# A change to a kernel

A Trainium2 kernel in Tile. Each change is traced through the code before it is run; then its result is given, and at the end why.

## The inputs

From the reference program:

~~~python
D_MODEL = 1024
BATCH = 1
SEQ = 256
DEPTH = 2
NORM_EPS = 1e-6
GLA_HEADS = 4
GLA_DV = D_MODEL // 8
GLA_DK = GLA_DV // 2
GLA_LOWRANK = 16
GLA_TAU = 16.0
GLA_CHUNK = 64
NSA_HEADS = 8
NSA_KV_GROUPS = 2
NSA_HEAD_DIM = D_MODEL // 16
CMP_BLOCK = 32
CMP_STRIDE = 16
CMP_HIDDEN = 4 * NSA_HEAD_DIM
SEL_BLOCK = 64
N_SELECT = 8
WINDOW = 512
Q_BLOCK = 128
D_INNER = 2 * D_MODEL
SSM_HEAD_DIM = 64
SSM_HEADS = D_INNER // SSM_HEAD_DIM
SSM_GROUPS = 4
SSM_STATE = 128
CONV_K = 4
SSM_CHUNK = 64
CONV_CH = D_INNER + 2 * SSM_GROUPS * SSM_STATE
FFN_DENSE = ((8 * D_MODEL // 3 + 127) // 128) * 128
N_EXPERTS = 8
TOP_K = 2
FFN_EXPERT = 7 * D_MODEL // 2
N_EVEN = (DEPTH + 1) // 2
N_ODD = DEPTH // 2
HYB_SPLITS = (GLA_HEADS * GLA_DK, GLA_HEADS * GLA_DK, GLA_HEADS * GLA_DV, GLA_LOWRANK, GLA_HEADS * GLA_DV,
              NSA_HEADS * NSA_HEAD_DIM, 6 * NSA_KV_GROUPS * NSA_HEAD_DIM, 3 * NSA_HEADS)
HYB_IN = sum(HYB_SPLITS)
SSM_SPLITS = (D_INNER, CONV_CH, SSM_HEADS)
~~~

The reference program's inputs, by name, type and shape:

~~~text
x: float32 [1, 256, 1024]
c: float32 [1, 1024]
hyb_norm: float32 [1, 1024]
hyb_mod_w: float32 [1, 1024, 3072]
hyb_mod_b: float32 [1, 3072]
hyb_w_in: float32 [1, 1024, 2856]
gla_gk_up: float32 [1, 16, 256]
gla_gk_bias: float32 [1, 256]
gla_out_norm: float32 [1, 128]
nsa_cmp_pe: float32 [1, 2, 32, 64]
nsa_cmp_w1: float32 [1, 2, 2048, 256]
nsa_cmp_w2: float32 [1, 2, 256, 64]
hyb_w_out: float32 [1, 1024, 1024]
dense_norm: float32 [1, 1024]
dense_mod_w: float32 [1, 1024, 3072]
dense_mod_b: float32 [1, 3072]
dense_w_gu: float32 [1, 1024, 5632]
dense_w_down: float32 [1, 2816, 1024]
ssm_norm: float32 [1, 1024]
ssm_mod_w: float32 [1, 1024, 3072]
ssm_mod_b: float32 [1, 3072]
ssm_w_in: float32 [1, 1024, 5152]
ssm_conv_w: float32 [1, 4, 3072]
ssm_conv_b: float32 [1, 3072]
ssm_dt_bias: float32 [1, 32]
ssm_a_log: float32 [1, 32]
ssm_d: float32 [1, 32]
ssm_gate_norm: float32 [1, 2048]
ssm_w_out: float32 [1, 2048, 1024]
moe_norm: float32 [1, 1024]
moe_mod_w: float32 [1, 1024, 3072]
moe_mod_b: float32 [1, 3072]
moe_router: float32 [1, 1024, 8]
moe_w_gu: float32 [1, 8, 1024, 7168]
moe_w_down: float32 [1, 8, 3584, 1024]
final_norm: float32 [1024]
~~~

## The kernel

This version passes the check below. Parts that the changes do not touch are left out, as marked.

~~~python
from contextlib import ExitStack
import numpy as np
import concourse.bass as bass
import concourse.tile as tile
from concourse import mybir
from concourse._compat import with_exitstack
F32 = mybir.dt.float32
BF16 = mybir.dt.bfloat16
F32R = mybir.dt.float32r
I32 = mybir.dt.int32
AF = mybir.ActivationFunctionType
OP = mybir.AluOpType
AX = mybir.AxisListType
D, T, KD = 1024, 256, 8
EPS = 1e-6
NEG = -1e30
FD = 2816
FE = 3584
NE = 8
CHUNKS = (1024, 1024, 1024, 512)
NS = 32
NGS = (3, 2, 3, 2, 3, 2, 3, 2)
NG = max(NGS)
CAP = NG * NS
PLACE_RANK = (0, 4, 1, 5, 2, 6, 3, 7)
MODS = ("hyb", "dense", "ssm", "moe")
# ... lines 27 to 32 left out
_PC_ALL = _PC["gkb"][0]
# ... lines 34 to 40 left out
_CS_EARLY = _CS["gmask"][0]
SSM_ORDER = "m p c p c c c c p c c p c c c c p c c c p p c p c c c p c p c c c c c p c p c p c c p c c p c c c c c c c c t c c c c c c c c c c c"
HYB_ORDER = "c s c k s s S k m u u k 0 g b V S g 1 V b m S u g m V F F S m m F g g m g V m g g g F o g o m g V g o g g g S o"
def _consts():
    i = np.arange(128)
    c = np.zeros((128, _cs_w), np.float32)
    def put(n, a):
        s, w = _CS[n]
        a = np.asarray(a, np.float32)
        c[:a.shape[0], s:s + w] = a.reshape(a.shape[0], w)
# ... lines 51 to 54 left out
    put("iota", np.tile(i, (128, 1)))
    e = np.arange(8)
    put("eprev", np.tile((e[None, :] < e[:, None]).reshape(1, 64), (128, 1)))
    put("prank", np.tile(PLACE_RANK, (128, 1)))
    put("pcap", np.tile(np.array(NGS) * NS, (128, 1)))
# ... lines 60 to 86 left out
def _layout(v):
# ... lines 88 to 90 left out
    def cols(a):
        return a.reshape(-1, 128).T
    def ktile(w, n):
        return w.reshape(w.shape[0] // 128, 128, -1, n).transpose(2, 1, 0, 3)
    def chans(w):
        return ktile(w, 128).reshape(-1, 2, 128, 8, 128).transpose(0, 2, 1, 3, 4)
    pc = np.zeros((128, _pc_w), np.float32)
    def put(n, a):
        s, w = _PC[n]
        pc[:a.shape[0], s:s + w] = a.reshape(a.shape[0], w)
# ... lines 101 to 120 left out
    put("gon", np.tile(f["gla_out_norm"][0], (128, 1)))
# ... lines 122 to 153 left out
def trunk_kernel(ctx: ExitStack, tc: tile.TileContext, d: dict, out: bass.AP):
    nc = tc.nc
    V, S, G, PE = nc.vector, nc.scalar, nc.gpsimd, nc.tensor
    PSUM = bass.MemoryType.PSUM
    act = S.activation
    cst = ctx.enter_context(tc.tile_pool(name="cst", bufs=1))
    raw_p = ctx.enter_context(tc.tile_pool(name="raw", bufs=6))
    sm = ctx.enter_context(tc.tile_pool(name="sm", bufs=2))
    ps_p = ctx.enter_context(tc.tile_pool(name="ps", bufs=2, space=PSUM))
    def pbank(tag):
        return ps_p.tile([128, 512], F32, name=tag, bufs=4 if tag == "pa" else 2)
    x = cst.tile([128, 2, D], F32, name="x")
    cs = cst.tile([128, _CS_EARLY], F32, name="cs")
    pc = cst.tile([128, _PC_ALL], F32, name="pc")
    scb = cst.tile([128, D], F32, name="scb")
# ... lines 169 to 173 left out
    def P(n):
        s, w = _PC[n]
        return pc[:, s:s + w]
    def K(n):
        s, w = _CS[n]
        return cs[:, s:s + w]
    ident = K("ident")
    raws, hls = [(raw_p, 6)], []
    turn = {"raw": 0, "hl": 0}
    def ring(which):
        pools = raws if which == "raw" else hls
        i = turn[which] % sum(n for _, n in pools)
        turn[which] += 1
        for p, n in pools:
            if i < n:
                return p
            i -= n
    def load(ap):
        ap = ap.rearrange("p a b c -> p (a b c)") if len(ap.shape) == 4 else ap.rearrange("p a b -> p (a b)")
        r = ring("raw").tile([128, 2048], F32, name="raw")
        nc.sync.dma_start(r[:, :ap.shape[1]], ap)
        return r[:, :ap.shape[1]]
    hi_last, lo_last = [None], [None]
    def split(r, after=()):
        n = r.shape[1]
        p = ring("hl")
        hi = p.tile([128, 1024], F32R, name="wh")
        lo = p.tile([128, 1024], F32R, name="wl")
        with ExitStack() as ax:
            for i in after.pop(0) if after else ():
                ax.enter_context(tc.issue_after(i.ins))
            hi_last[0] = S.copy(hi[:, :n], r)
            lo_last[0] = V.tensor_sub(lo[:, :n], r, hi[:, :n].bitcast(F32))
        return hi[:, :n], lo[:, :n]
    def halves(ap, after=()):
        r = load(ap)
        n = r.shape[1] // 2
        for j in range(2):
            yield split(r[:, j * n:(j + 1) * n], after)
    def by_k(w, n):
        return [t.rearrange("p (k n) -> p k n", k=n) for t in w]
    def mm3(ps, a, b, start, stop, **kw):
        PE.matmul(ps, a[0], b[0], start=start, stop=False, **kw)
        PE.matmul(ps, a[0], b[1], start=False, stop=False, **kw)
        return PE.matmul(ps, a[1], b[0], start=False, stop=stop, **kw)
    scT = cst.tile([128, 8], F32, name="scT")
    macc = {m: cst.tile([128, 24], F32, name="mac_" + m) for m in MODS}
    junk_p = ctx.enter_context(tc.tile_pool(name="junk", bufs=1))
    def mod_load(m, j0, j1):
        for j in range(j0, j1):
            r = load(d[m + "_mod"][j])
            for q in range(2):
                jk = junk_p.tile([128, D], BF16, name="junk")
                V.scalar_tensor_tensor(jk, r[:, q * D:(q + 1) * D], 1.0, scb, op0=OP.mult, op1=OP.mult,
                                       accum_out=macc[m][:, 2 * j + q:2 * j + q + 1])
    def mod_cols(m, ks=(0, KD)):
        k0, k1 = 2 * ks[0], 2 * ks[1]
        sh, sc = macc[m][:, k0:k1:2], macc[m][:, k0 + 1:k1:2]
        V.tensor_add(macc[m][:, k0:k1], macc[m][:, k0:k1], P(m + "_b")[:, k0:k1])
        V.scalar_tensor_tensor(sc, sc, 1.0, P(m + "_nw")[:, ks[0]:ks[1]], op0=OP.add, op1=OP.mult)
        return sc, sh
    def mod_gate(m, g=None):
        g = cst.tile([128, D], F32, name="gate") if g is None else g
        V.tensor_add(macc[m][:, 16:], macc[m][:, 16:], P(m + "_b")[:, 16:])
        for h in range(2):
            ps = pbank("pc")
            for q in range(4):
                k = 4 * h + q
                PE.matmul(ps[:, q * 128:(q + 1) * 128], macc[m][:, 16 + k:17 + k].to_broadcast([128, 128]), ident,
                          start=True, stop=True)
            S.copy(g[:, h * 512:(h + 1) * 512], ps)
        return g
    def mod_part(m, c, part):
        ps = pbank("pc")
        for e in range(2):
            r = load(d[m + "_modT"][c, e])
            for q in range(4):
                PE.matmul(ps[32 * q:32 * q + 32], scT[:, 4 * e + q:4 * e + q + 1].to_broadcast([128, 32]),
                          r[:, q * 512:(q + 1) * 512], start=e == 0, stop=e == 1)
        S.copy(part, ps)
        return m, c, part
# ... lines 255 to 270 left out
    def rsqrt_(v, shape, pool=None, names=("rsy", "rst")):
        y = (pool or sm).tile(shape, F32, name=names[0])
        t = (pool or sm).tile(shape, F32, name=names[1])
        act(t, v, AF.Ln)
        act(y, t, AF.Exp, scale=-0.5)
        V.tensor_mul(t, y, y)
        V.scalar_tensor_tensor(t, t, -0.5, v, op0=OP.mult, op1=OP.mult)
        V.scalar_tensor_tensor(y, t, 1.5, y, op0=OP.add, op1=OP.mult)
        return y
    def exp_ln_after(ins):
        with tc.issue_after(ins.ins):
            S.preload_act_table_set("natural_log_exp_and_others")
    xss = [cst.tile([128, 1], F32, name=f"xss{i}") for i in range(4)]
    def x_square(b, hf):
        jk = junk_p.tile([128, D], BF16, name="junk")
        return act(jk[:, :512], x[:, b, hf * 512:(hf + 1) * 512], AF.Square, scale=D ** -0.5,
                   accum_out=xss[2 * b + hf])
    def x_rstd(b):
        v, t, y = (sm.tile([128, 1], F32, name=n) for n in ("xv", "rst", "rsy"))
        V.scalar_tensor_tensor(v, xss[2 * b], EPS, xss[2 * b + 1], op0=OP.add, op1=OP.add)
        act(t, v, AF.Ln)
        ex_last[0] = act(y, t, AF.Exp, scale=-0.5)
        V.scalar_tensor_tensor(t, y, v, y, op0=OP.mult, op1=OP.mult)
        rs_last[0] = V.scalar_tensor_tensor(y, t, -3.0, y, op0=OP.add, op1=OP.mult)
        return y
    ax = ctx.enter_context(ExitStack())
    hls.append((ax.enter_context(tc.tile_pool(name="hl", bufs=4)), 4))
    act_p = ax.enter_context(tc.tile_pool(name="act", bufs=1))
    def hpair():
        return (act_p.tile([128, KD, T], F32R, name="hh"), act_p.tile([128, KD, T], F32R, name="hl"))
    def split_act(hi, lo, ps, A=None, B=None, on_act=False):
        if A is None:
            S.copy(hi, ps)
            V.tensor_sub(lo, ps, hi.bitcast(F32))
            return
        act(hi, ps, AF.Identity, bias=B, scale=A)
        f = sm.tile(list(ps.shape), F32, name="hf")
        if on_act:
            act(f, ps, AF.Identity, bias=B, scale=A)
        else:
            V.tensor_scalar(f, ps, A, B, op0=OP.mult, op1=OP.add)
        V.tensor_sub(lo, f, hi.bitcast(F32))
    def x_diag(b, y):
        dg = sm.tile([128, 128], F32, name="dg")
        ins = V.tensor_scalar(dg, ident, y, -0.5, op0=OP.mult, op1=OP.mult)
        return dg, ins
    def norm_T(dg, sink):
        for k in range(KD):
            if k % 2 == 0:
                ps = pbank("pb")
            o_ = (k % 2) * T
            for b in range(2):
                PE.matmul(ps[:, o_ + b * 128:o_ + (b + 1) * 128], x[:, b, k * 128:(k + 1) * 128], dg[b],
                          start=True, stop=True)
            sink(k, ps[:, o_:o_ + T])
    def norm_h(m, dg):
        A, B = mod_cols(m)
        h = hpair()
        norm_T(dg, lambda k, ps: split_act(h[0][:, k], h[1][:, k], ps, A[:, k:k + 1], B[:, k:k + 1], k % 2))
        return h
    def proj_ch(h, w, ps, m=128):
        w3 = by_k(w, KD)
        for k in range(KD):
            mm3(ps, [t[:, k] for t in w3], [h[0][:, k], h[1][:, k]], k == 0, k == KD - 1)
    def proj_pair(h, ap):
        ps = pbank("pb")
        for j, w in enumerate(halves(ap)):
            proj_ch(h, w, ps[:, j * T:(j + 1) * T])
        return ps
    proj_last = [None]
    def proj_first(h, aps, after):
        ws = [by_k(w, KD) for ap in aps for w in halves(ap, after)]
        pss = [pbank("pa") for _ in range(4)]
        for k in range(KD):
            for w, ps in zip(ws, pss):
                proj_last[0] = mm3(ps[:, :T], [t[:, k] for t in w], [h[0][:, k], h[1][:, k]], k == 0, k == KD - 1)
        return pss
    def out_proj(act1, w, pa, first, last, banks=range(4)):
        for i in banks:
            b, hf = divmod(i, 2)
            mm3(pa[i], [t[:, b * 128:(b + 1) * 128] for t in act1],
                [t[:, hf * 512:hf * 512 + 512] for t in w], first, last)
    def out_last(acts, ws, pa, gate, diag=True, then=None):
        dg = []
        rs.clear()
        for i in range(4):
# ... lines 357 to 361 left out
            t = sm.tile([128, 512], F32, name="res", bufs=1)
# ... lines 363 to 374 left out
    def resets(pool, p, n, c, name="resets"):
        t = pool.tile([p, n], BF16, name=name)
        G.memset(t, 1.0)
        G.memset(t.rearrange("p (a b) -> p a b", b=c)[:, :, 0:1], 0.0)
        return t
    def neg_softplus(pool, xt, shape, names=("sp_e", "sp_l", "sp_t")):
        e = pool.tile(shape, F32, name=names[0])
        l = pool.tile(shape, F32, name=names[1])
        V.scalar_tensor_tensor(l, xt, -1.0, xt, op0=OP.mult, op1=OP.min)
        act(e, l, AF.Exp)
        act(l, e, AF.Ln, bias=1.0)
        t = pool.tile(shape, F32, name=names[2])
        V.tensor_scalar(t, e, 1.0, -1.0, op0=OP.add, op1=OP.add)
        V.tensor_sub(e, e, t)
        V.tensor_add(l, l, e)
        return l
# ... lines 391 to 400 left out
    with ExitStack() as hx:
        hp = hx.enter_context(tc.tile_pool(name="hyb", bufs=1))
        hw = hx.enter_context(tc.tile_pool(name="hybw", bufs=2))
        hc = hp.tile([128, _cs_w - _CS_EARLY], F32, name="hc")
        ph = hp.tile([128, _pc_w - _PC_ALL], F32, name="ph")
        def PH(n):
            s, w = _PC[n]
            return ph[:, s - _PC_ALL:s - _PC_ALL + w]
        def KH(n):
            s, w = _CS[n]
            return hc[:, s - _CS_EARLY:s - _CS_EARLY + w]
        xnT = [hp.tile([128, 4, T], F32, name=n) for n in ("mbh", "mbl")]
        def keep(k, ps):
            if k % 2:
                S.copy(xnT[k // 4][:, k % 4], ps)
            else:
                V.tensor_copy(xnT[k // 4][:, k % 4], ps)
# ... lines 418 to 420 left out
        for k in range(KD):
            mod_load("hyb", k, k + 1)
            A, B = mod_cols("hyb", (k, k + 1))
# ... lines 424 to 433 left out
        cmpT = hp.tile([128, 2, T], F32, name="cmpT")
        kT = hp.tile([128, 2, T], F32, name="kT")
        qbT = hp.tile([128, 4, T], F32, name="qbT")
        qa = hp.tile([128, 2, T], F32, name="qa")
        ka = hp.tile([128, 2, T], F32, name="ka")
        f2 = lambda t: t.rearrange("p a b -> p (a b)")
        dsts = [(qa, 0.125), (ka, 1.0)]
        for t, ps in zip((cmpT, kT), pc4):
# ... lines 442 to 444 left out
        vtok = hp.tile([128, 2, 256], F32, name="vtok")
        sig = hp.tile([128, 2, 24], F32, name="sig")
        lrT = hp.tile([16, T], F32, name="lrT")
        va = hp.tile([128, 2, 512], F32, name="va")
        ra = hp.tile([128, 2, 512], F32, name="ra")
        def chan(c):
            ps = pbank("pa")
            for j, w in enumerate(halves(d["w_ch"][c])):
                proj_ch(h, w, ps[:, j * T:(j + 1) * T])
            t, sc = dsts[c]
            act(f2(t), ps, AF.Copy, scale=sc)
# ... lines 456 to 472 left out
        def sm_done(pt, pe):
            for b in range(2):
                S.copy(vtok[:, b], pt[b][:, :256])
                act(sig[:, b], pt[b][:, 256:280], AF.Exp, scale=-1.0)
            V.tensor_scalar(sig, sig, 1.0, None, op0=OP.add)
            V.reciprocal(sig, sig)
            S.copy(lrT, pe[:16, :T])
# ... lines 480 to 483 left out
        kcT = hp.tile([128, 15], F32, name="kcT")
        vcb = hp.tile([128, 4, 128], F32, name="vcb")
        dup = KH("dup").rearrange("p (g m) -> p g m", g=2)
        cw2 = PH("cw2").rearrange("p (a t n) -> p a t n", a=2, t=2)
        blk = hp.tile([128, 16, 2, 16], F32, name="blk")
        G.memset(blk, 0.0)
        def compress(a):
            w1 = [load(d["cw1"][a, e]).rearrange("p (j n) -> p j n", j=8) for e in range(2)]
            pd = pbank("pc")
            for g in range(2):
                PE.matmul(pd[:, g * T:(g + 1) * T], dup[:, g], cmpT[:, a], start=True, stop=True)
                sh = hw.tile([128, T], F32, name="sh")
# ... lines 496 to 508 left out
            part = hw.tile([128, 256], F32, name="sh")
# ... lines 510 to 514 left out
            xs = hw.tile([128, 64], F32, name="gx")
            u = hw.tile([128, 64], F32, name="gu")
# ... lines 517 to 532 left out
            else:
                vc = hw.tile([128, 128], F32, name="vc", bufs=1)
# ... lines 535 to 543 left out
        cpT = hp.tile([128, T], F32, name="cpT")
        def cmp_branch():
# ... lines 546 to 551 left out
            cp = hp.tile([128, 16, 16], F32, name="cp")
# ... lines 553 to 557 left out
            cm = hp.tile([128, 16], F32, name="cm")
# ... lines 559 to 575 left out
        def scores(r):
            pr = [[hw.tile([128, 2, 128 * (q + 1)], F32, name=f"pr{q}{g}") for g in range(2)] for q in range(2)]
            nm = hw.tile([128, 2, 2, 2], F32, name="nm")
            sd = hw.tile([128, 2, 2, 2], F32, name="sd")
# ... lines 580 to 599 left out
        def values(pr, po):
            for a in range(2):
                tT = []
                for g in range(2):
# ... lines 604 to 607 left out
                    tT.append(hw.tile([128, 384], F32, name="tT"))
# ... lines 609 to 615 left out
        def all_scores():
            for r in range(4):
                prs.append(scores(r))
                yield
        def all_values():
            for r in range(4):
                pos_.append(pbank("pa"))
                values(prs[r], pos_[r])
                yield
        def finish():
            for r in range(4):
                PE.matmul(pos_[r][:, :T], vcb[:, r], cpT, start=False, stop=True, skip_group_check=True)
                split_act(mb[0][:, r], mb[1][:, r], pos_[r][:, :T])
                yield
        pa = []
        def out_nsa():
            pa.extend(pbank("pa") for _ in range(4))
            for i in (2, 3):
                for j, w in enumerate(halves(d["w_out"][i])):
                    k = 2 * i + j
                    out_proj((mb[0][:, k - 4], mb[1][:, k - 4]), w, pa, k == 4, False)
                    yield
        ma = []
        def gla():
# ... lines 640 to 644 left out
            gx = hw.tile([128, 512], F32, name="glx", bufs=1)
# ... lines 646 to 650 left out
            cum = hp.tile([128, 8, 64], F32, name="sp_t")
            V.tensor_tensor_scan(f2(cum), resets(hp, 128, 512, 64), gx, 0.0, op0=OP.mult, op1=OP.add)
            eb = hp.tile([128, 2, T], F32, name="eb")
            ex = hp.tile([128, 512], F32, name="sp_e")
            act(f2(eb), f2(cum), AF.Exp, scale=1.0 / 16)
            act(ex, f2(cum), AF.Exp, scale=-1.0 / 16)
            en = hp.tile([128, 8, 64], F32, name="sp_l")
# ... lines 658 to 669 left out
            kt = hp.tile([128, 2, 2, 128], F32, name="kt")
            S.copy(kt.rearrange("p b t n -> p (b t n)"), pkt)
            yield
            st = [None] + [hp.tile([128, 2, 128], F32, name=f"st{n}") for n in range(1, 4)]
# ... lines 674 to 690 left out
            gss = hp.tile([128, 8], F32, name="gss")
            og = ra.rearrange("p b (h v) -> p b h v", h=4)
            for b in range(2):
                bs = slice(b * 128, (b + 1) * 128)
                at = hw.tile([128, 2, 2, 128], F32, name="at", bufs=1)
# ... lines 696 to 702 left out
                for p in range(2):
# ... lines 704 to 707 left out
                    for t in range(2):
# ... lines 709 to 715 left out
                        jk = junk_p.tile([128, D], BF16, name="junk")
# ... lines 717 to 732 left out
        gate = cst.tile([128, D], F32, name="gate")
        def mods():
            for c in (4, 5):
                mod_load("hyb", 2 * c, 2 * c + 2)
                yield
            mod_gate("hyb", gate)
            yield
            for c in range(4):
                if c in (0, 3):
                    mod_load("dense", 2 * c, 2 * c + 2)
                else:
                    mod_sum(*mod_part("dense", c, hw.tile([128, 512], F32, name="at", bufs=1)))
                yield
        def consts():
            nc.sync.dma_start(hc, d["cs"][:, _CS_EARLY:])
            yield
            nc.sync.dma_start(ph, d["pc"][:, _PC_ALL:])
        mb = [hp.tile([128, 4, T], F32R, name=n) for n in ("mbh", "mbl")]
        steps = dict(c=consts(), s=toks(d["w_sm"], sm_done, 16), k=compress(0), u=compress(1), b=cmp_branch(), S=all_scores(),
                     V=all_values(), F=finish(), g=gla(), m=mods(), o=out_nsa())
# ... lines 753 to 761 left out
        dgs, after = out_last([(ma[0][:, k], ma[1][:, k]) for k in range(4)], ws, pa, gate)
        dgs = [g[1] for g in dgs]
    raws.append((ctx.enter_context(tc.tile_pool(name="raw2", bufs=3, side="right")), 3))
    late = ctx.enter_context(tc.tile_pool(name="late", bufs=1, side="right"))
    px = ctx.enter_context(ExitStack())
    part_p = px.enter_context(tc.tile_pool(name="part", bufs=2))
    parts = [mod_part("dense", c, part_p.tile([128, 512], F32, name="part")) for c in (4, 5)]
    h = norm_h("dense", dgs)
    with ExitStack() as dx:
        dp = dx.enter_context(tc.tile_pool(name="dns", bufs=3))
        last = [None]
        def swiglu(g, u):
            sg = dp.tile([128, T], F32, name="sg")
            last[0] = act(sg, g, AF.Silu)
            a = dp.tile([128, T], F32, name="a")
            V.tensor_mul(a, sg, u)
            ah = dp.tile([128, T], F32R, name="ah", bufs=6)
            al = dp.tile([128, T], F32R, name="al", bufs=6)
            S.copy(ah, a)
            V.tensor_sub(al, a, ah.bitcast(F32))
            return ah, al
        def gate_up(f):
            ps = proj_pair(h, d["d_gu"][f])
            return swiglu(ps[:, :T], ps[:, T:])
        pss = proj_first(h, [d["d_gu"][0], d["d_gu"][1]], after)
        gate = cst.tile([128, D], F32, name="gate")
# ... lines 788 to 792 left out
        pa = [pbank("pa") for _ in range(4)]
# ... lines 794 to 801 left out
        fw = scb
        nc.sync.dma_start(fw, bass.AP(tensor=d["fnorm"].tensor, offset=d["fnorm"].offset, ap=[[0, 128], [1, D]]))
        exp_ln_after(last[0])
        ws = [w for j in (9, 10) for w in halves(d["d_dn"][j])]
        dgs, after = out_last(acts[18:], ws, pa, gate)
        dgs = [g[1] for g in dgs]
    parts = [mod_part("moe", c, part_p.tile([128, 512], F32, name="part")) for c in (4, 5)]
    h = norm_h("ssm", dgs)
    with ExitStack() as sx:
        sy = sx.enter_context(tc.tile_pool(name="ssmy", bufs=3))
        sp = sx.enter_context(tc.tile_pool(name="ssm", bufs=1))
        sw = sx.enter_context(tc.tile_pool(name="ssmw", bufs=2))
        pdt = pbank("pb")
        proj_ch(h, split(load(d["s_dt"])), pdt[:32, :T], 32)
        dx_ = sw.tile([32, T], F32, name="sq")
        act(dx_, pdt[:32, :T], AF.Identity, bias=P("dtb")[:32])
        l = neg_softplus(sw, dx_, [32, T], ("fo", "fo", "seg"))
        dtv = sw.tile([32, T], F32, name="sq")
        V.scalar_tensor_tensor(dtv, dx_, 0.0, l, op0=OP.max, op1=OP.add)
        ea = sp.tile([32, 1], F32, name="ea")
        act(ea, P("alog")[:32], AF.Exp)
        V.tensor_scalar(dx_, dtv, ea, -1.0, op0=OP.mult, op1=OP.mult)
        cum = sw.tile([32, T], F32, name="fo")
        V.tensor_tensor_scan(cum, resets(sw, 32, T, 128, "seg"), dx_, 0.0, op0=OP.mult, op1=OP.add)
        chl = sp.tile([64, T], F32R, name="chl")
        S.copy(chl[:32], cum)
        V.tensor_sub(chl[32:], cum, chl[:32].bitcast(F32))
        pick = sp.tile([64, 32], F32R, name="pick")
        S.copy(pick, K("sel32")[:64])
        dtd = sw.tile([32, 128], F32, name="ms", bufs=1)
# ... lines 832 to 836 left out
        tk = sp.tile([128, 5, 32], F32, name="tk")
        S.copy(tk.rearrange("p a h -> p (a h)"), pk[:, :160])
        cw = P("cw").rearrange("p (c k) -> p c k", k=4)
        def conv(acc, ps, c):
            act(acc, ps, AF.Identity, bias=P("cb")[:, c:c + 1], scale=cw[:, c, 3:4])
            for i in (1, 2, 3):
                V.scalar_tensor_tensor(acc[:, i:], ps[:, :T - i], cw[:, c, 3 - i:4 - i], acc[:, i:],
                                       op0=OP.mult, op1=OP.add)
        xz = {}
        def s_proj(g):
            xbc = sw.tile([128, 6, T], F32, name="xbc")
            zs = sw.tile([128, 4, T], F32, name="zs", bufs=1)
# ... lines 849 to 876 left out
        def s_core(g):
# ... lines 878 to 882 left out
            cbm = sw.tile([128, 3, 128], F32, name="cbm", bufs=1)
# ... lines 884 to 886 left out
            xd = sw.tile([128, 3, 512], F32, name="xd", bufs=1)
            def x_tok(c):
                px = pbank("pc")
                for j in range(4):
                    PE.transpose(px[:, j * 128:(j + 1) * 128], xT[:, j, c * 128:(c + 1) * 128], ident)
                for o_, i in ((c, c),) + (((2, 4),) if c == 0 else ()):
                    V.tensor_mul(xd[:, o_].rearrange("p (h n) -> p h n", h=8),
                                 px.rearrange("p (h n) -> p h n", h=8),
                                 tk[:, i, 8 * g:8 * g + 8, None].to_broadcast([128, 8, 64]))
            def cums(j):
                pcu = pbank("pb")
                for e in range(2):
                    hh = 8 * g + 2 * j + e
                    PE.matmul(pcu[:, e * T:(e + 1) * T], pick[:, hh:hh + 1].to_broadcast([64, 128]), chl,
                              start=True, stop=True)
                return pcu
# ... lines 903 to 907 left out
            for j in range(4):
                h0 = 8 * g + 2 * j
                sg = sw.tile([128, 2, 2, 128], F32, name="seg")
# ... lines 911 to 914 left out
                fo = sw.tile([128, 2, 128], F32, name="fo")
# ... lines 916 to 924 left out
                for e in range(2):
                    o_, cc = slice(64 * e, 64 * e + 64), slice(128 * j + 64 * e, 128 * j + 64 * e + 64)
                    PE.matmul(py[o_, :128], xd[:, 0, cc], sg[:, e, 0], start=True, stop=True)
                    PE.matmul(py[o_, 128:T], xd[:, 1, cc], sg[:, e, 1], start=True, stop=False)
                    PE.matmul(py[o_, 128:T], xd[:, 2, cc], fo[:, e], start=False, stop=True)
                V.scalar_tensor_tensor(y[:, j], xT[:, j], P("dsk")[:, 4 * g + j:4 * g + j + 1], py[:, :T],
                                       op0=OP.mult, op1=OP.add)
                V.tensor_mul(y[:, j], y[:, j], zs[:, j])
                yield
            yt = sy.tile([128, 4, T], F32, name="y") if g < 3 else sw.tile([128, 4, T], F32, name="zs", bufs=1)
            act(yt, y, AF.Square)
            pms = pbank("pc")
            for j in range(4):
                PE.matmul(pms[32 * j:32 * j + 32, :T], K("ones")[:, :32], yt[:, j], start=True, stop=True)
            ms = sw.tile([128, T], F32, name="ms", bufs=1)
# ... lines 940 to 952 left out
        for _ in s_proj(0):
            pass
        yh = [t[:, 4 * i:4 * i + 4] for t in hpair() for i in range(2)]
        yl = []
        def y_split(g):
            p, n, b = ((sy, "yl", 2), (sy, "yl", 2), (sw, "xbc", 2), (sy, "y", 3))[g]
            yl.append(p.tile([128, 4, T], F32R, name=n, bufs=b))
            S.copy(yh[g], ys[g])
            V.tensor_sub(yl[g], ys[g], yh[g].bitcast(F32))
        pa = []
        def outs():
            pa.extend(pbank("pa") for _ in range(4))
            for j in range(6):
                if j % 2 == 0:
                    y_split(j // 2)
                for q, w in enumerate(halves(d["s_out"][j])):
                    g, i = j // 2, 2 * (j % 2) + q
                    out_proj((yh[g][:, i], yl[g][:, i]), w, pa, j == 0 and q == 0, False)
                    yield
        gate = cst.tile([128, D], F32, name="gate")
        def mods():
            for p in parts:
                mod_sum(*p)
            yield
            mod_gate("ssm", gate)
        br = cst.tile([128, 8], F32, name="br")
        ra = cst.tile([128, KD, 8], F32, name="ra")
        A, B = mod_cols("moe")
        def router():
            V.tensor_scalar(fw, fw, -0.5, None, op0=OP.mult)
            V.tensor_scalar(A, A, -0.5, None, op0=OP.mult)
            r3 = P("router").rearrange("p (k e) -> p k e", k=KD)
            V.tensor_mul(ra, r3, A[:, :, None].to_broadcast([128, KD, 8]))
            rb = sw.tile([128, KD, 8], F32, name="ms", bufs=1)
            V.tensor_mul(rb, r3, B[:, :, None].to_broadcast([128, KD, 8]))
            V.tensor_reduce(br, rb.rearrange("p k e -> p e k"), axis=AX.X, op=OP.add)
            pbr = pbank("pc")
            PE.matmul(pbr[:, :8], K("ones"), br, start=True, stop=True)
            S.copy(br, pbr[:, :8])
            yield
# ... lines 993 to 1002 left out
        xT = act_p.tile([128, 2, KD, 128], F32, name="hh")
        copied = [None]
        def logits(b, hf):
            ps = pbank("pb")
            ks = range(4 * hf, 4 * hf + 4)
            for q, k in enumerate(ks):
                PE.transpose(ps[:, q * 128:(q + 1) * 128], x[:, b, k * 128:(k + 1) * 128], ident)
            copied[0] = (V.tensor_copy if b and hf else S.copy)(
                xT[:, b, 4 * hf:4 * hf + 4].rearrange("p k n -> p (k n)"), ps)
            for k in ks:
                PE.matmul(pl[b][:, :128].rearrange("p (a e) -> p a e", e=8), xT[:, b, k],
                          ra[:, k, None, :].to_broadcast([128, 16, 8]), start=k == 0, stop=k == KD - 1)
        dgs, _ = out_last([(yh[3][:, i], yl[3][:, i]) for i in range(4)], ws, pa, gate, False, logits)
    px.close()
    ax.close()
    raws.append((ctx.enter_context(tc.tile_pool(name="raw3", bufs=7, side="right")), 7))
    with ExitStack() as mx:
        mp = mx.enter_context(tc.tile_pool(name="moe", bufs=1))
        mw = mx.enter_context(tc.tile_pool(name="moew", bufs=2))
        L, rk, mk, mr, po_ = (late.tile([128, 2, 8], F32, name=n) for n in ("L", "rk", "mk", "mr", "po_"))
        c1, c2 = (late.tile([128, 8, 8], F32, name=n) for n in ("c1", "c2"))
        iota = K("iota")
        pg0 = [pbank("pb") for _ in range(2)]
        s0 = mp.tile([128, 2, CAP], F32, name="s0")
        rx = mp.tile([128, 2], F32, name="rx")
        pp = pbank("pa")
        pw = pbank("pa")
        def run_on(after):
            with tc.issue_after(after.ins):
                return PE.matmul(pw, ident, cs[:, :512], start=True, stop=True)
        for b in range(2):
            V.scalar_tensor_tensor(L[:, b], pl[b][:, :8], dgs[b][0], br, op0=OP.mult, op1=OP.add)
# ... lines 1035 to 1042 left out
            if b == 0:
                w0 = PE.matmul(pp[:, 8:16], K("ones"), mk[:, 0], start=True, stop=False)
            run_on(w0)
            V.tensor_scalar(mr[:, b], rk[:, b], 1.5, dgs[b][0], op0=OP.is_lt, op1=OP.mult)
            V.tensor_copy(po_[:, b], pp[:, 8 * b:8 * b + 8])
            V.tensor_scalar(s0[:, b], iota[:, :CAP], po_[:, b, 0:1], mr[:, b, 0:1], op0=OP.is_equal, op1=OP.mult)
            for k in range(KD):
                w0 = PE.matmul(pg0[k // 5][:, k % 5 * CAP:(k % 5 + 1) * CAP], x[:, b, k * 128:(k + 1) * 128],
                               s0[:, b], start=b == 0 and k % 5 == 0, stop=b == 1, skip_group_check=True)
            if b == 0:
                run_on(run_on(w0))
        gx = mp.tile([128, 4, KD, CAP], F32, name="gx")
        gs = mp.tile([128, NE, 2], F32, name="gs")
        mkp, pop, gep = (mp.tile([128, 2, 8], F32, name=n) for n in ("mkp", "pop", "gep"))
        ge = mp.tile([128, 2, 8], F32, name="ge")
        at_place = {}
        for k in range(KD):
            src = pg0[k // 5][:, k % 5 * CAP:(k % 5 + 1) * CAP]
            if k % 2:
                act(gx[:, 0, k], src, AF.Identity, bias=B[:, k:k + 1], scale=A[:, k:k + 1])
            else:
                V.tensor_scalar(gx[:, 0, k], src, A[:, k:k + 1], B[:, k:k + 1], op0=OP.mult, op1=OP.add)
        xc = mp.tile([128, 2, D], F32, name="xc")
        def slots(places):
            m_, p_ = (mk, po_) if places == (0,) else (mkp, pop)
            sl = mw.tile([128, 2, 5 * NS], F32, name="sl", bufs=1)
            off = [sum(NGS[q] for q in places[:i]) * NS for i in range(len(places) + 1)]
            for b in range(2):
                for i, e in enumerate(places):
                    V.tensor_scalar(sl[:, b, off[i]:off[i + 1]], iota[:, :off[i + 1] - off[i]], p_[:, b, e:e + 1],
                                    m_[:, b, e:e + 1], op0=OP.is_equal, op1=OP.mult)
            return sl, off
        def gather(places):
            sl, off = slots(places)
            W = off[-1]
            sr = mw.tile([128, 2, 5 * NS], F32, name="sr", bufs=1)
            for b in range(2):
                V.tensor_scalar(sr[:, b, :W], sl[:, b, :W], rx[:, b:b + 1], None, op0=OP.mult)
            for k in range(KD):
# ... lines 1082 to 1086 left out
                for i, e in enumerate(places):
                    src, dst = pgx[:, off[i]:off[i + 1]], gx[:, e % 4, k, :NGS[e] * NS]
                    if (k + i) % 2:
                        act(dst, src, AF.Identity, bias=B[:, k:k + 1], scale=A[:, k:k + 1])
                    else:
                        V.tensor_scalar(dst, src, A[:, k:k + 1], B[:, k:k + 1], op0=OP.mult, op1=OP.add)
            yield
            back(places, sl, off)
        def back(places, sl, off):
            quads = [(i, e, q) for i, e in enumerate(places) for q in range(-(-NGS[e] // 2))]
            stT = mw.tile([128, len(quads), 2, 2, 128], F32R, name="stT", padded_shape=[128, 3, 2, 2, 128])
# ... lines 1098 to 1100 left out
            for z, (i, e, q) in enumerate(quads):
                pst = pbank("pc")
                for b in range(2):
                    for j in range(4):
                        PE.matmul(pst[32 * j:32 * j + 32, b * 128:(b + 1) * 128], col(b, group(i, e, q, j)), ident,
                                  start=True, stop=True)
                for h in range(2):
                    act(stT[:, z, h].rearrange("p b n -> p (b n)"), pst[:, :256], AF.Copy,
                        scale=K("half")[:, h:h + 1])
            pgt = pbank("pc")
            for z, (i, e, q) in enumerate(quads):
# ... lines 1112 to 1115 left out
            for z, (i, e, q) in enumerate(quads):
                V.tensor_copy(gs[:, e, q:q + 1], pgt[:, z:z + 1])
                at_place[e, q] = stT[:, z]
        up_last = [None]
        def strips(ps, parts, start, stop):
            for j, (lhs, rhs) in enumerate(parts):
                up_last[0] = PE.matmul(ps[32 * j:32 * j + 32, :rhs.shape[1]], lhs, rhs, start=start, stop=stop)
        expert = [0] * NE
        def weights(e, w, *at):
            if e == 0:
                return w[(0,) + at]
            return w[(bass.ds(expert[e], 1),) + at].rearrange("a p k n -> p a k n")
        def gate_up(e, c):
            w = CHUNKS[c] // 2
            ps = [pbank("pa") for _ in range(NGS[e])]
            n = 512 // w
            for i in range(KD // n):
# ... lines 1133 to 1140 left out
        def turn_a(e, a, w):
            at = mw.tile([128, 2 * NG, 128], F32, name="at", bufs=1)
            m = w // 128
            todo = [(r, q) for r in range(NGS[e]) for q in range(m)]
            for i in range(0, len(todo), 4):
                pt_ = pbank("pc")
                n = len(todo[i:i + 4])
                for j, (r, q) in enumerate(todo[i:i + 4]):
                    PE.transpose(pt_[:, j * 128:(j + 1) * 128], a[:, r, q * 128:(q + 1) * 128], ident)
                (V.tensor_copy if i else S.copy)(at[:, i:i + n].rearrange("p a n -> p (a n)"), pt_[:, :n * 128])
            return at
        def down(e, c, at, py):
            m = CHUNKS[c] // 512
            n = NGS[e]
            def part(blk, f, r, h):
                j, f_ = divmod(f, m)
                o_ = f % 2 * D + h * 512
                return at[:, r * m + f_, 32 * j:32 * j + 32], blk[:, o_:o_ + 512]
            for i in range(2 * m):
                blk = load(weights(e, d["e_dn"], 4 * c + i))
                for f in (2 * i, 2 * i + 1):
                    strips(py[0], [part(blk, f, r, h) for r in range(2) for h in range(2)],
                           c == 0 and f == 0, c == 3 and f == 4 * m - 1)
                if n == 3:
                    strips(py[1], [part(blk, f, 2, h) for f in (2 * i, 2 * i + 1) for h in range(2)],
                           c == 0 and i == 0, c == 3 and i == 2 * m - 1)
        def scaled(e, py):
            yh, yl = (mw.tile([128, 2, 512], F32R, name=n, bufs=1) for n in ("yh", "yl"))
            for q, p in enumerate(py):
                V.scalar_tensor_tensor(y_, p, gs[:, e, q:q + 1], gate2, op0=OP.mult, op1=OP.mult)
                S.copy(yh[:, q], y_)
                V.tensor_sub(yl[:, q], y_, yh[:, q].bitcast(F32))
            return yh, yl
        def scatter(e, y, h):
            n = -(-NGS[e] // 2)
            ds = slice(h * 512, h * 512 + 512)
            pso = [pbank("pc") for _ in range(2)]
            for b in range(2):
                for i, (q, p) in enumerate((q, p) for q in range(n) for p in y):
                    PE.matmul(pso[b], at_place[e, q][:, h, b], p[:, q], start=i == 0, stop=i == 2 * n - 1)
                V.tensor_add(x[:, b, ds], x[:, b, ds], pso[b])
        pn = pbank("pa")
        for b in range(2):
            PE.matmul(pn[:, :8], K("ones"), mk[:, b], start=b == 0, stop=b == 1)
        f0 = mp.tile([128, 2, 8], F32, name="f0")
        f1 = mp.tile([128, 2, 8], F32, name="f1")
        V.tensor_scalar(f0, rk, 0.0, None, op0=OP.is_equal)
        V.tensor_scalar(f1, rk, 1.0, None, op0=OP.is_equal)
        v0 = mp.tile([128, 4, 2], F32, name="v0")
        tm = mp.tile([128, 2, 8], F32, name="tm")
# ... lines 1191 to 1203 left out
        nt = mp.tile([128, 8], F32, name="nt")
        V.tensor_copy(nt, pn[:, :8])
        exc = mp.tile([128, 8], F32, name="exc")
# ... lines 1207 to 1213 left out
        V.tensor_reduce(nt, c1, axis=AX.X, op=OP.add)
# ... lines 1215 to 1217 left out
        V.tensor_reduce(nt, c1, axis=AX.X, op=OP.add)
        ids = mp.tile([128, 8], I32, name="ids")
# ... lines 1220 to 1224 left out
        capx = mp.tile([128, 8], F32, name="capx")
# ... lines 1226 to 1228 left out
        mxc = mp.tile([128, 1], F32, name="mxc")
        V.tensor_reduce(mxc, exc, axis=AX.X, op=OP.max)
        V.tensor_scalar(mxc, mxc, 0.0, None, op0=OP.max)
        mxi = mp.tile([128, 1], I32, name="mxi")
        V.tensor_copy(mxi, mxc)
        both = cst.tile([128, D], F32, name="gate")
        gate2, y_ = both[:, :512], both[:, 512:]
        def moe_gate():
            V.tensor_add(macc["moe"][:, 16:], macc["moe"][:, 16:], P("moe_b")[:, 16:])
            ps = pbank("pc")
            for q in range(4):
                for j in range(4):
                    k = 16 + 4 * (j % 2) + q
                    PE.matmul(ps[32 * j:32 * j + 32, q * 128:(q + 1) * 128],
                              macc["moe"][:, k:k + 1].to_broadcast([128, 32]), ident, start=True, stop=True)
            S.copy(gate2, ps)
        prev = y = None
        for e in range(NE):
            nxt = gather(tuple(range(e + 1, min(e + 3, NE)))) if e % 2 == 0 else iter(())
            if e:
                expert[e] = nc.values_load(ids[0:1, e:e + 1], engines=[mybir.EngineType.SP], min_val=0, max_val=NE - 1)
            for c in range(len(CHUNKS)):
                w = CHUNKS[c] // 4
                up = gate_up(e, c)
                pg = next(up)
                if prev:
                    at = turn_a(prev[0], prev[2], CHUNKS[prev[1]] // 4)
                if y is not None:
                    next(up)
                    scatter(y[0], y[1], 1)
                    y = None
                for i, _ in enumerate(up):
                    if i == 2 and (e, c) != (0, 0):
                        next(nxt, None)
                sg = mw.tile([128, NG, 256], F32, name="sg", bufs=1)
                for r in range(NGS[e]):
                    last = act(sg[:, r, :w], pg[r][:, :w], AF.Silu)
                    V.tensor_mul(sg[:, r, :w], sg[:, r, :w], pg[r][:, w:2 * w])
                if (e, c) == (0, 0):
                    with tc.issue_after(up_last[0].ins):
# ... lines 1269 to 1274 left out
                if prev:
                    pe_, pc_, _, py_ = prev
                    down(pe_, pc_, at, py_)
                    if pc_ == len(CHUNKS) - 1:
                        y = pe_, scaled(pe_, py_)
                        scatter(pe_, y[1], 0)
                if c == 0:
                    py = [pbank("pb") for _ in range(-(-NGS[e] // 2))]
                prev = e, c, sg, py
            for _ in nxt:
                pass
        exp_ln_after(last)
        down(NE - 1, len(CHUNKS) - 1, turn_a(NE - 1, sg, w), py)
        y = scaled(NE - 1, py)
        for h in range(2):
            scatter(NE - 1, y, h)
        def final():
            xf = ring("raw").tile([128, 2048], F32, name="raw").rearrange("p (b n) -> p b n", b=2)
            h0, h1 = slice(0, 512), slice(512, D)
            for b in range(2):
                G.tensor_mul(xf[:, b, h0], x[:, b, h0], fw[:, h0])
            x_square(0, 0)
            x_square(1, 0)
            x_square(0, 1)
            y = [x_rstd(0)]
            jk = mw.tile([128, 512], F32, name="sg", bufs=1)
            V.scalar_tensor_tensor(jk, x[:, 1, h1], 1.0 / D, x[:, 1, h1], op0=OP.mult, op1=OP.mult,
                                   accum_out=xss[3])
            y.append(x_rstd(1))
            for b in range(2):
                V.scalar_tensor_tensor(xf[:, b, h1], x[:, b, h1], y[b], fw[:, h1], op0=OP.mult, op1=OP.mult)
                with tc.issue_after(ex_last[0].ins):
                    act(xf[:, b, h0], xf[:, b, h0], AF.Copy, scale=y[b])
                for s in (h1, h0):
                    nc.sync.dma_start(out[0, b * 128:(b + 1) * 128, s], xf[:, b, s])
        final()
        nmax = nc.values_load(mxi[0:1, 0:1], min_val=0, max_val=T)
        with tc.If(nmax > 0):
            for b in range(2):
                V.tensor_sub(po_[:, b], po_[:, b], capx)
            gate = cst.tile([128, D], F32, name="gate")
            for h_ in range(2):
                ps = pbank("pc")
                for q in range(4):
                    k = 4 * h_ + q
                    PE.matmul(ps[:, q * 128:(q + 1) * 128], macc["moe"][:, 16 + k:17 + k].to_broadcast([128, 128]),
                              ident, start=True, stop=True)
                S.copy(gate[:, h_ * 512:(h_ + 1) * 512], ps)
            with tc.For_i(0, NE, 1) as e:
                for base in (0, 128):
                    s2 = mw.tile([128, 2, 128], F32, name="sl", bufs=1)
                    s2r = mw.tile([128, 2, 128], F32, name="sr", bufs=1)
                    s2t = mw.tile([128, 2, 128], F32, name="yh", bufs=1)
# ... lines 1328 to 1332 left out
                    for k in range(KD):
                        ks = slice(k * 128, (k + 1) * 128)
                        pgx = pbank("pc")
                        for b in range(2):
# ... lines 1337 to 1339 left out
                    for b in range(2):
                        PE.transpose(pst[:, b * 128:(b + 1) * 128], s2[:, b], ident)
                    S.copy(s2t.rearrange("p b n -> p (b n)"), pst[:, :256])
                    pgt = pbank("pc")
                    for b in range(2):
                        PE.matmul(pgt[:, 0:1], s2[:, b], ge[:, b, 0:1], start=b == 0, stop=b == 1)
                    V.tensor_copy(mxc, pgt[:, 0:1])
                    py = [pbank("pb") for _ in range(2)]
                    for f0 in range(0, FE, 512):
                        c, h_ = divmod(f0, 1024)
                        pgu = [pbank("pa") for _ in range(2)]
                        for k in range(KD):
                            if c < 3:
# ... lines 1353 to 1361 left out
                        sg = mw.tile([128, 512], F32, name="sg", bufs=1)
                        act(sg, pgu[0], AF.Exp, scale=-1.0)
                        V.tensor_scalar(sg, sg, 1.0, None, op0=OP.add)
                        V.reciprocal(sg, sg)
                        V.tensor_mul(sg, sg, pgu[0])
                        V.tensor_mul(sg, sg, pgu[1])
                        pt_ = pbank("pc")
                        for q in range(4):
                            PE.transpose(pt_[:, q * 128:(q + 1) * 128], sg[:, q * 128:(q + 1) * 128], ident)
                        at = mw.tile([128, 512], F32, name="at", bufs=1)
                        S.copy(at, pt_)
                        for f in range(4):
                            if f % 2 == 0:
                                r = load(d["e_dn"][bass.ds(e, 1), f0 // 256 + f // 2].rearrange("a p k n -> p a k n"))
                            for n in range(2):
                                PE.matmul(py[n], at[:, f * 128:(f + 1) * 128],
                                          r[:, (f % 2) * D + n * 512:(f % 2) * D + n * 512 + 512],
                                          start=f0 == 0 and f == 0, stop=f0 == FE - 512 and f == 3)
                    for n in range(2):
                        ns = slice(n * 512, (n + 1) * 512)
                        yo = mw.tile([128, 512], F32, name="yl", bufs=1)
                        V.scalar_tensor_tensor(yo, py[n], mxc, gate[:, ns], op0=OP.mult, op1=OP.mult)
                        for b in range(2):
                            pso = pbank("pc")
                            PE.matmul(pso, s2t[:, b], yo, start=True, stop=True)
                            V.tensor_add(x[:, b, ns], x[:, b, ns], pso)
                for t in (po_, mk, ge):
                    V.tensor_copy(tm[:, :, :7], t[:, :, 1:])
                    V.tensor_copy(t[:, :, :7], tm[:, :, :7])
            final()
def kernel(**inputs):
    import concourse.bacc as _bacc
    from concourse.bass_utils import run_bass_kernel_spmd as _run
    arrays = _layout(inputs)
    nc = _bacc.Bacc("TRN2", target_bir_lowering=False, num_devices=1)
    aps = {k: nc.dram_tensor(f"in_{k}_dram", a.shape, mybir.dt.from_np(a.dtype), kind="ExternalInput").ap()
           for k, a in arrays.items()}
    out = nc.dram_tensor("out_0_dram", (1, T, D), F32, kind="ExternalOutput").ap()
    with tile.TileContext(nc) as tc:
        trunk_kernel(tc, aps, out)
    r = _run(nc, [{f"in_{k}_dram": a for k, a in arrays.items()}], core_ids=[0])
    return r.results[0]["out_0_dram"]
~~~

## The check

Each version is built for the chip and then run in the instruction-level simulator with its race detector on. The run must end, and the outputs must be finite and agree with the reference within bounds. A version can fail by a data race, a semaphore race, a deadlock, NaN or inf, wrong values, a read of memory that it has not written, or a refusal by the build. The simulator fills memory that was never written with NaN and refuses most reads of bytes that still belong to an earlier tile. Tile gives a tile its slot at its first write; tiles of one tag take their slots in the order in which the code first writes them, while other ready work may be reordered; a deadlock over slots is found when the kernel is built.

## Change 1, to the kernel above

~~~diff
--- before.py
+++ after.py
@@ -1284,10 +1284,24 @@
             for _ in nxt:
                 pass
         exp_ln_after(last)
-        down(NE - 1, len(CHUNKS) - 1, turn_a(NE - 1, sg, w), py)
-        y = scaled(NE - 1, py)
-        for h in range(2):
-            scatter(NE - 1, y, h)
+        at = turn_a(NE - 1, sg, w)
+        pso = [[pbank("pa") for h in range(2)] for b in range(2)]
+        for b in range(2):
+            for h in range(2):
+                PE.matmul(pso[b][h], ident, x[:, b, h * 512:h * 512 + 512], start=True, stop=False)
+        down(NE - 1, len(CHUNKS) - 1, at, py)
+        yh, yl = (mw.tile([128, 2, 512], F32R, name=n, bufs=1) for n in ("yh", "yl"))
+        for q in range(2):
+            s = slice(q * 256, q * 256 + 256)
+            V.scalar_tensor_tensor(y_[:, s], py[0][:, s], gs[:, NE - 1, 0:1], gate2[:, s], op0=OP.mult, op1=OP.mult)
+            S.copy(yh[:, 0, s], y_[:, s])
+        for q in range(2):
+            s = slice(q * 256, q * 256 + 256)
+            V.tensor_sub(yl[:, 0, s], y_[:, s], yh[:, 0, s].bitcast(F32))
+        for b in range(2):
+            for h in range(2):
+                for p in (yh, yl):
+                    PE.matmul(pso[b][h], at_place[NE - 1, 0][:, h, b], p[:, 0], start=False, stop=p is yl)
         def final():
             xf = ring("raw").tile([128, 2048], F32, name="raw").rearrange("p (b n) -> p b n", b=2)
             h0, h1 = slice(0, 512), slice(512, D)
@@ -1307,7 +1321,19 @@
                     act(xf[:, b, h0], xf[:, b, h0], AF.Copy, scale=y[b])
                 for s in (h1, h0):
                     nc.sync.dma_start(out[0, b * 128:(b + 1) * 128, s], xf[:, b, s])
-        final()
+        xf = ring("raw").tile([128, 2048], F32, name="raw").rearrange("p (b n) -> p b n", b=2)
+        for b in range(2):
+            for h in range(2):
+                jk = junk_p.tile([128, D], BF16, name="junk")
+                act(jk[:, :512], pso[b][h], AF.Square, scale=D ** -0.5, accum_out=xss[2 * b + h])
+            y = x_rstd(b)
+            for h in range(2):
+                s = slice(h * 512, h * 512 + 512)
+                V.scalar_tensor_tensor(xf[:, b, s], pso[b][h], y, fw[:, s], op0=OP.mult, op1=OP.mult)
+                (nc.sync, S)[h].dma_start(out[0, b * 128:(b + 1) * 128, s], xf[:, b, s])
+        for b in range(2):
+            for h in range(2):
+                S.copy(x[:, b, h * 512:h * 512 + 512], pso[b][h])
         nmax = nc.values_load(mxi[0:1, 0:1], min_val=0, max_val=T)
         with tc.If(nmax > 0):
             for b in range(2):
~~~

### Trace

1. Hunks.
- Tail: `turn_a` moves into `at`. Four `pbank("pa")` banks `pso[b][h]` are taken, and four identity matmuls write `x` into them with `start=True, stop=False`.
- Then comes `down`. `scaled` is opened up into column halves on `y_`, `yh`, `yl` (tags unchanged), with only index 0 written.
- Eight F32R matmuls with `at_place[7, 0]` add into `pso`. The adds into `x` are gone.
- Output: the first `final()` call is replaced by Squares out of PSUM, `x_rstd`, a scaling into `xf`, and DMAs on `nc.sync` and `S`. Four `S.copy` write `x` back. `final` stays defined for the `If`.

2. Is a "pa" slot free? The tag has 4 bufs, "pb" 2 and "pc" 2, so 8 banks in all, which is all of PSUM. At e=7, c=3 `NGS[7]` is 2, so `pg` holds two "pa" banks. Their readers are `act(sg[:, r, :w], pg[r][:, :w], AF.Silu)` and the `V.tensor_mul` after it, written before this point. `turn_a` reads only `sg` and takes "pc": `todo` has r=0,1 and q=0 (m = 128//128 = 1), one bank. The third and fourth `pso` tiles inherit these slots or older ones. None of the releases needs anything after `pso`. `pn`, `pp` and `pw` have their last accesses far earlier. No cycle over slots.

3. Is `x` complete when the identity matmuls read it? Expert 6 ends at e=7, c=0, where `prev` is (6, 3): `scatter(6, ..., 0)` runs there and `y` is set. At c=1, `scatter(y[0], y[1], 1)` runs and `y = None`. At c=3, `prev` is (7, 2), so no scatter is left. Expert 7 is the only part missing. The program order gives the matmuls a RAW dependency on those adds.

4. Does accumulation hold? Each `pso[b][h]` is a [128,512] fp32 tile, one whole bank. The identity matmul has `start=True` over 128 partitions: it clears the bank's bits, overwrites and sets the bits of all 512 columns. The Trainium skill (PSUM page) warns that a seed written by ScalarE or VectorE is unsafe, and names an identity matmul with `first_mm` as the way. That is the path taken here. Between seed and addends, `down` writes only `py[0]`, a "pb" bank, so no second `start` touches the `pso` banks. The addends run p=yh with stop False, then p=yl with stop True, since `p is yl` compares the same object. Seed operands are both F32 and addend operands both F32R. Each instruction pairs equal dtypes and PSUM accumulates in fp32.

5. Are the expert 7 operands the same as `scatter`'s? There n = -(-2//2) = 1, so q=0 only, and `at_place[e, q][:, h, b]` times `p[:, q]` gives `[:, h, b]` and `p[:, 0]`. The change uses these. Writer of `at_place[7, 0]`: the gather at e=6 for places (7,), through `back`, whose printed part sets `at_place[e, q] = stT[:, z]`. The tag `stT` has 2 bufs and no later allocation, so the slot is still this tile's. The last `down` with n=2 fills only `py[0]`, with four strips (r, h) at partitions 0, 32, 64, 96; all 128 rows are written, with stop at f = 4m-1 = 3 for m=1. `i` runs 0,1 and f reaches 3. Good.

6. Column halves: q=0 covers 0:256 and q=1 covers 256:512. The names `q` and `gs[:, NE - 1, 0:1]` must not be mixed: `gs` has column 0, matching the single quad. `gs[:, 7, 0:1]` is written in `back`. `y_` is columns 512: of `both`, separate from `gate2`. `yh[:, 0, s]` is written before `yl[:, 0, s]` reads it, both halves. Index 1 of `yh` and `yl` is never written; does anything read it? The matmuls take `p[:, 0]` only. Closed. `V.scalar_tensor_tensor` has one PSUM input, `py[0]`, with `gate2` in SBUF: legal.

7. Norm. For b: Square with scale D**-0.5 and accumulators xss[2b], xss[2b+1] gives the mean square over 2×512 columns, and `x_rstd(b)` adds exactly these and EPS. It returns (t - 3)·y, which is -2·rstd at t = 1. `fw` carries -0.5 from `router`, so pso·y·fw has the right sign and size. The old halves did the same product in another order. Junk is BF16 with an fp32 accumulator in `xss`, as in `x_square`. The [128,1] tiles have two slots for the two values of b. Square, Ln, Exp and Copy run after the preload; a missing function would need a load, which is a matter of time.

8. Can ScalarE and VectorE touch one `pso` bank together? For b=0, VectorE reads `pso[0][h]` for `xf`, while ScalarE later does `S.copy(x[:, 0, ...], pso[0][h])`. Both are reads, and read against read also collides on chip. Between Square and the scaling, data through `y` orders them. Between the scaling and the copy nothing does in data, but Tile's bank tracker serializes any same-bank pair of two engines within a tensor, reads included. PE against ScalarE on these banks is ordered by data.

9. Output. `xf[:, b, s]` is written in full before each DMA, and an SBUF source from `S` is an HWDGE queue, with no cast or accumulate. The ACT queue waits for VectorE's scaling, which waits for ACT's earlier Exp: forward only. The four DMAs cover both b and both column halves, disjoint in `out`.

10. The `If`. Its loops add into `x` and then call `final()`, so `x` must hold the sum: the four copies write both b and both halves. Their WAR against the identity matmuls is a tracked dependency. The copies release the "pa" banks for `pgu`. `final()` rewrites `out` on `nc.sync`, where the earlier h=1 writes now come from the ACT queue. Is that pair ordered? One queue would not order completion either; the order rests on Tile's tracking of the `out` accesses, for both queues alike. A remainder of doubt stays here.

11. Names. `yh`, `yl`, `at`, `pso`, `y` and `h` are rebound in the outer function. `y_split` and `outs` close over the old `yh`, `yl`, but belong to the finished ssm part. `scatter`, `scaled`, `down` and `final` have their own. `w` is still 128. The raw ring is turned once before the `If`, as before. Tile shapes add no SBUF tag.

12. Weighing. No fault was found. The riskiest new access is the ScalarE copy-back beside VectorE's read of the same `pso` bank, closed by the serializing of same-bank pairs. Next comes the accumulation onto the PE-written seed, closed by `start=True` on the identity matmul. Rounding changes only in the order of a few fp32 sums. The forecast is that this version passes.

Verdict before the run: it passes the check (chance of passing: 86 in 100).

### Result

The version passed the check. It also gave the right result on a Trainium2 chip.

## Why change 1 passed

A near version deadlocked:

~~~text
DeadlockException: Deadlock detected!
Tile pa_12249 (needed by I-12186, BassTileLoopBlock from kernel.py::1349) is waiting for a slot of tag 'pa' (without tag= or offset=, a tile's tag is its name) of pool 'ps' (bufs=4); all of that tag's slots are held by pa_12067, pa_12068, pa_12069, pa_12070.
If the tiles on a line above must be live at the same time, raise bufs= for their tag or give some of them another tag.
  line 1426, in kernel: with tile.TileContext(nc) as tc:
~~~

From that version to this one:

~~~diff
--- before.py
+++ after.py
@@ -1291,16 +1291,16 @@
                 PE.matmul(pso[b][h], ident, x[:, b, h * 512:h * 512 + 512], start=True, stop=False)
         down(NE - 1, len(CHUNKS) - 1, at, py)
-        yh, yl = (mw.tile([128, 2, 256], F32R, name=n, bufs=1) for n in ("yh", "yl"))
+        yh, yl = (mw.tile([128, 2, 512], F32R, name=n, bufs=1) for n in ("yh", "yl"))
         for q in range(2):
             s = slice(q * 256, q * 256 + 256)
             V.scalar_tensor_tensor(y_[:, s], py[0][:, s], gs[:, NE - 1, 0:1], gate2[:, s], op0=OP.mult, op1=OP.mult)
-            S.copy(yh[:, q], y_[:, s])
-            V.tensor_sub(yl[:, q], y_[:, s], yh[:, q].bitcast(F32))
+            S.copy(yh[:, 0, s], y_[:, s])
+        for q in range(2):
+            s = slice(q * 256, q * 256 + 256)
+            V.tensor_sub(yl[:, 0, s], y_[:, s], yh[:, 0, s].bitcast(F32))
         for b in range(2):
             for h in range(2):
-                for q in range(2):
-                    for p in (yh, yl):
-                        PE.matmul(pso[b][h][:, q * 256:q * 256 + 256], at_place[NE - 1, 0][:, h, b], p[:, q],
-                                  start=False, stop=p is yl, skip_group_check=True)
+                for p in (yh, yl):
+                    PE.matmul(pso[b][h], at_place[NE - 1, 0][:, h, b], p[:, 0], start=False, stop=p is yl)
         def final():
             xf = ring("raw").tile([128, 2048], F32, name="raw").rearrange("p (b n) -> p b n", b=2)
@@ -1332,9 +1332,9 @@
                 V.scalar_tensor_tensor(xf[:, b, s], pso[b][h], y, fw[:, s], op0=OP.mult, op1=OP.mult)
                 (nc.sync, S)[h].dma_start(out[0, b * 128:(b + 1) * 128, s], xf[:, b, s])
+        for b in range(2):
+            for h in range(2):
+                S.copy(x[:, b, h * 512:h * 512 + 512], pso[b][h])
         nmax = nc.values_load(mxi[0:1, 0:1], min_val=0, max_val=T)
         with tc.If(nmax > 0):
-            for b in range(2):
-                for h in range(2):
-                    V.tensor_copy(x[:, b, h * 512:h * 512 + 512], pso[b][h])
             for b in range(2):
                 V.tensor_sub(po_[:, b], po_[:, b], capx)
~~~

The easiest break is over slots. Tag "pa" has `bufs=4`, and `pso` takes all four. The slow path under `tc.If(nmax > 0)` holds a `For_i` whose body takes `pgu = [pbank("pa") for _ in range(2)]`. The loop cannot get its slots until the `pso` tiles are released.

`S.copy(x[:, b, h * 512:h * 512 + 512], pso[b][h])` stands before the `If` and is the last reader of each bank, so the releases can come ahead of the block. In the near version the last readers were `V.tensor_copy` calls inside the `If`. Its message has the loop block waiting for a "pa" slot, with all four held by pa_12067 to pa_12070, evidently the `pso` tiles. Those copies also preceded the loop in program order, so order alone did not free the slots. Likely the `If`, scheduled as a unit, lets an outer tile go only after it; the message does not state that step.

The values hold too. The identity matmul seeds each bank with `start=True`, which the Trainium skill's PSUM page gives as the way to seed. The copies give `x` its full sum for the loop and for the `final()` inside the `If`, now its only call. The diff from the near version also widens the addend matmuls from 256 to 512 columns and reshapes `yh` and `yl`, but the message concerns slots only.

The trace in hindsight. The forecast was right. Step 10 decided it with "The copies release the "pa" banks for `pgu`", but it did not ask whether the place of the copies outside the `If` matters. Step 12 then ranked the same-bank reads as riskiest and left the slots out.

Step 7, "The old halves did the same product in another order": true of h0 only; h1 was already (x·y)·fw. Step 12, "Rounding changes only in the order of a few fp32 sums": the h0 product order changed, and `xss[3]` now comes from a ScalarE Square instead of a VectorE product.

The doubt in step 10 over `out` written from two queues is not settled for the slow path; whether the test's inputs enter the `If` is not shown.

To carry over. When a change keeps every slot of a PSUM tag live up to a conditional whose loop takes the same tag, check that the last reader of each tile stands before the conditional, not inside it.
